# A change to a kernel

A Trainium2 kernel in Tile. Each change is traced through the code before it is run; then its result is given, and at the end why.

## The inputs

From the reference program:

~~~python
D_MODEL = 1024
BATCH = 1
SEQ = 256
DEPTH = 1
DN_HEADS = 8
DN_HEAD_DIM = 128
DN_WIDTH = DN_HEADS * DN_HEAD_DIM
DN_CONV = 5
CHUNK = 64
SC_WIDTH = D_MODEL
SC_CONV = 3
N_BRANCH = 2
IN_SIZES = (3 * DN_WIDTH, DN_WIDTH, 2 * DN_HEADS, 2 * DN_HEADS, 3 * SC_WIDTH, N_BRANCH * D_MODEL)
IN_WIDTH = sum(IN_SIZES)
N_EXPERTS = 32
TOP_K = 4
D_FF = D_MODEL
SWIGLU_LIMIT = 7.0
SWIGLU_ALPHA = 1.702
MOE_BLOCK = 256
EPS = 1e-6
kernel_name = "hybrid_gdn_shortconv_moe_adaln_encoder"
_drawn_inputs = setup_inputs
def setup_inputs(seed: int = 0) -> dict:
    key = jax.random.key(seed)
    ks = jax.random.split(key, 24)
    nrm = lambda k, shape, s: jax.random.normal(k, shape, jnp.float32) * s
    dt = jnp.exp(jax.random.uniform(ks[6], (DEPTH, 2, DN_HEADS), jnp.float32,
                                    math.log(1e-3), math.log(1e-1)))
    return {
        "x": nrm(ks[0], (BATCH, SEQ, D_MODEL), 1.0),
        "c": nrm(ks[1], (BATCH, D_MODEL), 1.0),
        "ada_w": nrm(ks[2], (DEPTH, D_MODEL, 6 * D_MODEL), 0.5 * D_MODEL ** -0.5),
        "ada_b": nrm(ks[3], (DEPTH, 6 * D_MODEL), 0.02),
        "norm1_w": 1.0 + nrm(ks[4], (DEPTH, D_MODEL), 0.02),
        "w_in": nrm(ks[5], (DEPTH, D_MODEL, IN_WIDTH), D_MODEL ** -0.5),
        "conv_qkv_w": nrm(ks[7], (DEPTH, DN_CONV, 3 * DN_WIDTH), DN_CONV ** -0.5),
        "a_log": jnp.log(jax.random.uniform(ks[8], (DEPTH, 2, DN_HEADS), jnp.float32, 1.0, 16.0)),
        "dt_bias": dt + jnp.log(-jnp.expm1(-dt)),
        "onorm_w": 1.0 + nrm(ks[9], (DEPTH, DN_HEAD_DIM), 0.02),
        "w_up_a": nrm(ks[10], (DEPTH, DN_WIDTH, D_MODEL), DN_WIDTH ** -0.5),
        "conv_sc_w": nrm(ks[11], (DEPTH, SC_CONV, SC_WIDTH), SC_CONV ** -0.5),
        "w_out_sc": nrm(ks[12], (DEPTH, SC_WIDTH, D_MODEL), SC_WIDTH ** -0.5),
        "w_o": nrm(ks[13], (DEPTH, D_MODEL, D_MODEL), D_MODEL ** -0.5),
        "norm2_w": 1.0 + nrm(ks[14], (DEPTH, D_MODEL), 0.02),
        "router_w": nrm(ks[15], (DEPTH, D_MODEL, N_EXPERTS), D_MODEL ** -0.5),
        "router_b": nrm(ks[16], (DEPTH, N_EXPERTS), 0.01),
        "moe_w1": nrm(ks[17], (DEPTH, N_EXPERTS, D_MODEL, 2 * D_FF), D_MODEL ** -0.5),
        "moe_b1": nrm(ks[18], (DEPTH, N_EXPERTS, 2 * D_FF), 0.01),
        "moe_w2": nrm(ks[19], (DEPTH, N_EXPERTS, D_FF, D_MODEL), D_FF ** -0.5),
        "moe_b2": nrm(ks[20], (DEPTH, N_EXPERTS, D_MODEL), 0.01),
        "final_norm_w": 1.0 + nrm(ks[21], (D_MODEL,), 0.02),
    }
def setup_inputs(seed=0):
    import zlib
    import numpy as np
    out = dict(_drawn_inputs(seed))
    spreads = {}
    factors = {'norm1_w': 4.619,
     'onorm_w': 63.264,
     'norm2_w': 80.808,
     'router_b': 156.96,
     'moe_b1': 200.0,
     'moe_b2': 200.0,
     'final_norm_w': 21.367}
    for name, (base, spread) in spreads.items():
        noise = np.random.default_rng([zlib.crc32(name.encode()), seed]).standard_normal(out[name].shape)
        drawn = base * np.exp(spread * noise) if base else spread * noise
        out[name] = __import__('jax').numpy.asarray(drawn.astype(out[name].dtype))
    for name, factor in factors.items():
        out[name] = (out[name] * factor).astype(out[name].dtype)
    return out
~~~

## The kernel

This version passes the check below. Parts that the changes do not touch are left out, as marked.

~~~python
from contextlib import ExitStack
import concourse.bass as bass
import concourse.tile as tile
from concourse import mybir
from concourse.bass import ds
from concourse._compat import with_exitstack
from concourse.masks import make_identity
FT = mybir.dt.float32
FR = mybir.dt.float32r
BF = mybir.dt.bfloat16
I32 = mybir.dt.int32
AF = mybir.ActivationFunctionType
# ... lines 13 to 43 left out
def encoder_block(ctx, tc, x, c, ada_w, ada_b, norm1_w, w_in, conv_qkv_w, a_log, dt_bias, onorm_w,
# ... lines 45 to 936 left out
    moe = ctx.enter_context(tc.tile_pool(name="moe", bufs=1))
# ... lines 938 to 942 left out
    h2h = moe.tile([128, 2, D], FR, name="h2h")
    h2l = moe.tile([128, 2, D], FR, name="h2l")
# ... lines 945 to 950 left out
    iota = moe.tile([128, 128], FT, name="iota")
    io = dict(channel_multiplier=0, allow_small_or_imprecise_dtypes=True)
    G.iota(iota, pattern=[[1, 128]], base=1, **io)
    capr = moe.tile([128, NE], FT, name="capr")
# ... lines 955 to 957 left out
    tri_s = moe.tile([128, 128], FT, name="tri_s")
    G.affine_select(out=tri_s, in_=one_f, pattern=[[1, 128]], compare_op=OP.is_gt, fill=0.0,
                    base=0, channel_multiplier=-1)
    ecol = moe.tile([128, 2], FT, name="ecol")
# ... lines 962 to 964 left out
    tgt = moe.tile([128, NQ, 4], FT, name="tgt")
# ... lines 966 to 968 left out
    erow = moe.tile([128, NE], FT, name="erow")
    G.iota(erow, pattern=[[1, NE]], base=0, **io)
    j32 = moe.tile([1, NE, 8], FT, name="j32")
    G.iota(j32, pattern=[[0, NE], [32, 8]], base=0, **io)
    b1c, gtf = rbox[3], rbox[4]
    b2c = moe.tile([128, 256], FT, name="b2c")
    fw = moe.tile([128, D], FT, name="fw")
    rks = moe.tile([128, 2, 2, NE], FT, name="rks")
    perm = moe.tile([128, NE], FT, name="perm")
    pidx_i = moe.tile([1, NE], I32, name="pidx_i")
    nov = moe.tile([1, NE + 1], I32, name="nov")
    sel4 = moe.tile([128, 2, 4, NE], FT, name="sel4")
    mr = moe.tile([128, 2, NE + 4], FT, name="mr")
    nmx = moe.tile([128, 2], FT, name="nmx")
    den = moe.tile([128, 2], FT, name="den")
    ex = moe.tile([128, 2, NE], FT, name="ex")
    gat = moe.tile([128, 2, 4, NE], FT, name="gat")
    rk = moe.tile([128, 2, NE], FT, name="rk")
    cnt = moe.tile([128, 1], FT, name="cnt")
    key = moe.tile([128, 3], FT, name="key")
    keyr = moe.tile([128, NE], FT, name="keyr")
    mx = [moe.tile([128, 8], FT, name=f"mx{t}") for t in range(2)]
# ... lines 991 to 1154 left out
                order.sort(key=lambda x: x[1])
            for ff, pa in order:
                f = f0 + ff
                for j in range(4):
                    i = PE.matmul(ys[pa][j * 32:(j + 1) * 32, 0:n], aT[:, pa, f, j * 32:(j + 1) * 32],
                                  w[own[4 * pa + j] // 2][:, own[4 * pa + j] % 2, ff, :], start=f == 0, stop=f == KT - 1,
                                  tile_position=(0, 32 * j), skip_group_check=True)
                    if nf > 2:
                        pin(i)
        ysb = []
        for pa in range(2):
            y = work.tile([128, 512], FT, name="ysb", tag="ysb", bufs=2)[:, 0:n]
            V.tensor_tensor(y, ys[pa][:, 0:n], gtf[:, c0:c0 + n], op=OP.mult)
            ysb.append(y)
        combine([gt[:, 0], gt[:, 1]], ysb, c0, n)
    def route_rest():
        for t in range(2):
            V.tensor_copy(sel4[:, t, 1:4], sel4[:, t, 0:1].to_broadcast([128, 3, NE]))
        p = misc()
        PE.matmul(p[:, 0:NE], one_f, sel4[:, 0, 1], start=True, stop=False, skip_group_check=True)
        PE.matmul(p[:, 0:NE], one_f, sel4[:, 1, 1], start=False, stop=True, skip_group_check=True)
        for t in range(2):
            PE.matmul(p[:, NE:NE + 1], sel4[:, t].rearrange("p b e -> p (b e)"), one_f[:, 0:1],
                      start=t == 0, stop=t == 1, skip_group_check=True)
        V.tensor_copy(cnt, p[:, NE:NE + 1])
        V.tensor_scalar(ecol[:, 1:2], ecol[:, 0:1], 4.0, None, op0=OP.is_ge)
        V.scalar_tensor_tensor(key[:, 0:1], cnt, 32.0, ecol[:, 0:1], op0=OP.mult, op1=OP.subtract)
        V.scalar_tensor_tensor(keyr, p[:, 0:NE], 32.0, erow, op0=OP.mult, op1=OP.subtract)
        V.tensor_scalar(keyr, keyr, key[:, 0:1], None, op0=OP.is_gt)
        V.tensor_reduce(key[:, 1:2], keyr[:, 4:NE], axis=mybir.AxisListType.X, op=OP.add)
        V.tensor_tensor(key[:, 1:2], key[:, 1:2], ecol[:, 1:2], op=OP.mult)
        V.tensor_scalar(key[:, 2:3], ecol[:, 0:1], 4.0, 0.0, op0=OP.subtract, op1=OP.min)
        V.tensor_tensor(key[:, 1:2], key[:, 1:2], key[:, 2:3], op=OP.add)
        V.tensor_scalar(perm, tgt.rearrange("p q m -> p (q m)"), key[:, 1:2], None, op0=OP.is_equal)
        for t in range(2):
            A.activation(ex[:, t], lg[:, t, 0:NE], AF.Exp, bias=nmx[:, t:t + 1])
            V.scalar_tensor_tensor(ex[:, t], ex[:, t], 1.0, sel[:, t], op0=OP.mult, op1=OP.mult,
                                   accum_out=den[:, t:t + 1])
        V.reciprocal(den, den)
        for t in range(2):
            V.tensor_scalar(gat[:, t], ex[:, t, None, :].to_broadcast([128, 4, NE]), den[:, t:t + 1], None, op0=OP.mult)
        p = misc()
        for t in range(2):
            PE.transpose(p[0:NE, t * 128:(t + 1) * 128], rk[:, t], ident)
            PE.transpose(p[:, (2 + t) * 128:(3 + t) * 128], gat[:, t].rearrange("p b e -> p (b e)"), ident)
        rT = work.tile([NE, 2, 128], FT, name="rT", tag="ysb", bufs=2)
        A.copy(rT, p[0:NE, 0:256].rearrange("p (t n) -> p t n", t=2))
        gT = work.tile([128, 2, 128], FT, name="gT", tag="ysb", bufs=2)
        A.copy(gT, p[:, 256:512].rearrange("p (t n) -> p t n", t=2))
        p = misc()
        for i, src in enumerate((rT, gT)):
            for t in range(2):
                PE.matmul(p[:, (2 * i + t) * NE:(2 * i + t + 1) * NE], src[0:NE, t], perm[0:NE], start=True, stop=True)
        V.tensor_copy(rks, p[:, 0:4 * NE].rearrange("p (i t e) -> p i t e", i=2, t=2))
        p = misc()
        PE.matmul(p[0:1, 0:NE], ecol[0:NE, 0:1], perm[0:NE], start=True, stop=True)
        PE.matmul(p[0:1, NE:2 * NE], cnt[0:NE], perm[0:NE], start=True, stop=True)
        V.tensor_copy(pidx_i, p[0:1, 0:NE])
        ex1 = moe.tile([1, NE], FT, name="ex1")
        V.tensor_tensor(ex1, p[0:1, NE:2 * NE], capr[0:1], op=OP.subtract)
        no = moe.tile([1, NE, 8], FT, name="no")
        V.tensor_tensor(no, ex1[:, :, None].to_broadcast([1, NE, 8]), j32, op=OP.is_gt)
        nof = moe.tile([1, NE + 1], FT, name="nof")
        V.tensor_reduce(nof[:, 0:NE], no, axis=mybir.AxisListType.X, op=OP.add)
        V.tensor_reduce(nof[:, NE:NE + 1], nof[:, 0:NE], axis=mybir.AxisListType.X, op=OP.add)
        V.tensor_copy(nov, nof)
        for b in range(4):
            bs = slice(32 * b, 32 * b + 32)
            V.tensor_tensor(b2c[bs], b2c[bs], gtf[bs, 256 * b:256 * b + 256], op=OP.mult)
        for t in range(2):
            for b in range(4):
                p = misc()
                PE.matmul(p[:, 0:256], gT[32 * b:32 * b + 32, t], b2c[32 * b:32 * b + 32], start=True, stop=True,
                          tile_position=(32 * b, 0), skip_group_check=True)
                xv = x1[:, t, b * 256:(b + 1) * 256]
                V.tensor_tensor(xv, xv, p[:, 0:256], op=OP.add)
    P0 = slots_of(0)
    xq = xq_tile()
    for k2 in range(1, 4):
        norm_cols(slice(256 * k2, 256 * k2 + 256))
# ... lines 1235 to 1242 stand in the diff
        o = ssf[:, t, i:i + 1]
        junk = work.tile([128, 512], FT, name="junk", tag="th" if eng == "a" else "u", bufs=1)[:, 0:n]
        if eng == "a":
            A.activation(junk, xv, AF.Square, accum_out=o)
        else:
            V.scalar_tensor_tensor(junk, xv, 1.0, xv, op0=OP.mult, op1=OP.mult, accum_out=o)
    def finish_part(xf, i, engs="aa"):
        cs = slice(PARTS[i][0], PARTS[i][0] + PARTS[i][1])
        for t in range(2):
            square(t, i, engs[t])
        for t in range(2):
            V.tensor_tensor(xf[:, t, cs], x1[:, t, cs], fw[:, cs], op=OP.mult)
    for q in range(NQ):
        regs = None
        if q:
            _, regs = nc.values_load_multi_w_load_instructions(
                pidx_i[0:1, 4 * q:4 * q + 4], engines=[mybir.EngineType.SP], min_val=0, max_val=NE - 1)
        aT = work.tile([128, 2, KT, 128], FT, name="aT", tag="aT", bufs=1)
        box = []
        def mid0():
            if q:
                box.append(gates_of(q))
            if q == 1:
                for h in range(2):
                    row = work.tile([128, 512], FT, name="row", tag="u", bufs=1)[0:1]
                    nc.sync.dma_start(row, bass.AP(tensor=final_norm_w.tensor, offset=final_norm_w.offset + 512 * h,
                                                   ap=[[D, 1], [1, 512]]))
                    p = misc()
                    PE.matmul(p, one_f[0:1], row, start=True, stop=True)
                    A.copy(fw[:, 512 * h:512 * h + 512], p)
        def mid1():
            to_ff(gs, 0, aT)
            if q + 1 < NQ:
                box.append(slots_of(q + 1))
        gs = w1_half(q, 0, xq, bsel, regs, mid0)
        if q == 0:
            route_rest()
            box.append(gates_of(0))
        gs = w1_half(q, 1, xq, bsel, regs, mid1)
        if q + 1 < NQ:
            xq = gather(box[1])
            bsel = bias_rows(q + 1)
        else:
            xf = work.tile([128, KT, QS], FT, name="XT", tag="XT", bufs=1).rearrange("p (t a) b -> p t (a b)", t=2)
        to_ff(gs, 1, aT)
        for i, (c0, n) in enumerate(PARTS if q == NQ - 1 else ((0, 512), (512, 512))):
            w2_cols(q, c0, n, aT, box[0], regs)
            if q == NQ - 1 and i < len(PARTS) - 1:
                finish_part(xf, i)
    n_over = nc.values_load(nov[0:1, NE:NE + 1], min_val=0, max_val=8 * NE)
    with tc.If(n_over > 0), tc.tile_pool(name="over", bufs=1) as ov:
        V.tensor_tensor(rks[:, 0], rks[:, 0], capr[:, None, :].to_broadcast([128, 2, NE]), op=OP.subtract)
        with tc.For_i(0, NE, 1) as cp:
            pq = ov.tile([128, 2], FT, name="pq")
            V.tensor_copy(pq, rks[:, 0, :, ds(cp, 1)].rearrange("p t e -> p (t e)"))
            gq = ov.tile([128, 2], FT, name="gq")
            V.tensor_copy(gq, rks[:, 1, :, ds(cp, 1)].rearrange("p t e -> p (t e)"))
            ohe = ov.tile([128, 1], FT, name="ohe")
            V.tensor_copy(ohe, perm[:, ds(cp, 1)])
            e = nc.values_load(pidx_i[0:1, ds(cp, 1)], min_val=0, max_val=NE - 1)
            nb = nc.values_load(nov[0:1, ds(cp, 1)], min_val=0, max_val=8)
            with tc.For_i(0, nb, 1) as b:
                Po = ov.tile([128, 2, 32], FT, name="Po")
                Pg = ov.tile([128, 2, 32], FT, name="Pg")
                for t in range(2):
                    V.tensor_scalar(Po[:, t], iota[:, 0:32], pq[:, t:t + 1], None, op0=OP.is_equal)
                    V.tensor_scalar(Pg[:, t], iota[:, 0:32], pq[:, t:t + 1], gq[:, t:t + 1],
                                    op0=OP.is_equal, op1=OP.mult)
                V.tensor_scalar(pq, pq, -32.0, None, op0=OP.add)
                xo = ov.tile([128, KT, 32], FT, name="xo")
                p = misc()
                for k in range(KT):
                    n = 0
                    for t in range(2):
                        for hx in (h2h, h2l):
                            PE.matmul(p[:, k * 32:(k + 1) * 32], hx[:, t, k * 128:(k + 1) * 128].bitcast(FT),
                                      Po[:, t], start=n == 0, stop=n == 3, skip_group_check=True)
                            n += 1
                    A.activation(xo[:, k], p[:, k * 32:(k + 1) * 32], AF.Identity, scale=afc[:, k:k + 1],
                                 bias=mod[:, 24 + k:25 + k])
# ... lines 1323 to 1356 left out
        for i in range(len(PARTS) - 1):
            finish_part(xf, i)
    finish_part(xf, len(PARTS) - 1, "av")
    ss3 = moe.tile([128, 2], FT, name="ss3")
    rs3 = moe.tile([128, 2], FT, name="rs3")
    V.tensor_reduce(ss3, ssf, axis=mybir.AxisListType.X, op=OP.add)
# ... lines 1363 to 1394 left out
~~~

## The check

Each version is built for the chip and then run in the instruction-level simulator with its race detector on. The run must end, and the outputs must be finite and agree with the reference within bounds. A version can fail by a data race, a semaphore race, a deadlock, NaN or inf, wrong values, a read of memory that it has not written, or a refusal by the build. The simulator fills memory that was never written with NaN and refuses most reads of bytes that still belong to an earlier tile. Tile gives a tile its slot at its first write; tiles of one tag take their slots in the order in which the code first writes them, while other ready work may be reordered; a deadlock over slots is found when the kernel is built. The race detector takes semaphore waits and drains, with what follows from them, as order. Queue order serves between TensorE's matmuls and transposes, except in the row-tile case below; on another engine it does not order a compute instruction's write after an earlier compute instruction's read, whatever the distance. It also counts as data races, when nothing orders them, two engines on one PSUM bank and 32-partition quadrant, reads included; two matmuls from different row tiles of one tiling mode into one bank and quadrant; and two Pool instructions in which different Q7 cores both read or both write the same 16 partitions, the cores being counted from each operand's start partition. A wait on an engine's compute instruction covers its earlier compute instructions. Most reads of SBUF or PSUM bytes last written under another tensor's name are refused, padding included.

## Change 1, to the kernel above

~~~diff
--- before.py
+++ after.py
@@ -1235,8 +1235,8 @@
     for k in range(2):
         gather_part(P0, xq, (k,))
     bsel = bias_rows(0)
-    PARTS = ((0, 512), (512, 256), (768, 128), (896, 128))
-    ssf = moe.tile([128, 2, 4], FT, name="ssf")
+    PARTS = ((0, 512), (512, 256), (768, 256))
+    ssf = moe.tile([128, 2, len(PARTS)], FT, name="ssf")
     def square(t, i, eng="a"):
         c0, n = PARTS[i]
         xv = x1[:, t, c0:c0 + n]
~~~

### Trace

1. The diff has one hunk with two lines. `PARTS` goes from four column ranges, (0,512), (512,256), (768,128), (896,128), to three, (0,512), (512,256), (768,256). `ssf` goes from `[128, 2, 4]` to `[128, 2, len(PARTS)]`, that is `[128, 2, 3]`, in pool `moe` with `bufs=1`. Touched through them: `square`, `finish_part`, the last-q call of `w2_cols`, tags `ysb`, `th`, `u`, the PSUM tiles `ys`, the `If` block, and the reduce into `ss3`.

2. Coverage of columns. 0..511, 512..767, 768..1023 add to 1024 = D. No column is missed or doubled. The old list covered the same range.

3. Writers of `ssf`. `o = ssf[:, t, i:i + 1]` is written by `square(t, i, ...)`. In the last q (NQ-1), the loop enumerates i = 0, 1, 2; `if q == NQ - 1 and i < len(PARTS) - 1` calls `finish_part` for i = 0 and 1. After the `If`, `finish_part(xf, len(PARTS) - 1, "av")` writes i = 2 for t = 0 on ScalarE and t = 1 on VectorE. All 2*3 columns are written before `V.tensor_reduce(ss3, ssf, axis=X)`. Had the width stayed 4, column 3 would be unwritten NaN; the new shape follows `len(PARTS)`, so this closes.

4. Shape of the reduce. `ss3` is `[128, 2]` and `ssf` is `[128, 2, 3]`; reduction along the innermost axis gives `[128, 2]`. The innermost count 3 is legal for a reduce, which runs at 1x only.

5. Is a 256-wide part legal in `w2_cols`? i = 1 already had n = 256 at c0 = 512. Now i = 2 has c0 = 768, n = 256. The matmul writes `ys[pa][j*32:(j+1)*32, 0:n]`, 256 fp32 = 1024 bytes of a 2048-byte bank. The weight operand is `w[own[...] // 2][:, own % 2, ff, :]`, whose last dimension must equal n. The weight loading and the choice of `nf` and `order` are in left-out lines, but they took n = 256 for part 1 and n = 512 and 128 for others. Does `nf` depend on n, so that weight tiles hold constant bytes? `if nf > 2: pin(i)` suggests that nf varies with n; n = 256 was exercised in either case.

6. Does any left-out line key on c0, such as `c0 == 896` or `n == 128`? The printed part of `w2_cols` has `start=f == 0, stop=f == KT - 1`, `gtf[:, c0:c0 + n]`, and `combine(..., c0, n)`. gtf at 768..1023 is in range of the 1024 columns used by `gtf[bs, 256 * b:256 * b + 256]`. Whether a prefetch or order list keys on the last parts is in the left-out lines and is not decided here.

7. Scratch tiles. `junk` and `ysb` are allocated `[128, 512]` and sliced `[:, 0:n]`; their slots do not change. In the final call, `junk` takes `th` for ScalarE and `u` for VectorE, each with 256 columns written and not read.

8. Slot order: one fewer `w2_cols` call in the last q removes two `ysb` tiles and one `th` pair. Could a rotation parity matter? The `xf` tile on `XT` is allocated before the loop. No printed line names a slot by number. `ys` tags are in left-out lines.

9. The `If` block: `for i in range(len(PARTS) - 1): finish_part(xf, i)` recomputes parts 0 and 1, since `x1` may change there. Part 2 is computed after the block. The recompute rewrites `ssf` columns 0 and 1 and xf 0..767. Consistent.

10. The tail, lines 1363 to 1394, is left out. It scales `xf` by `rs3` and stores. If it indexed `PARTS[3]` the build would raise an index error; a loop over `PARTS` or over t would not. The printed lines all use `len(PARTS)`, and the old constant 4 was only in `ssf`, which the diff replaced. No printed line reads `ssf[:, :, 3]`.

11. Races. Final `finish_part` runs `A.activation(junk, xv, AF.Square, accum_out=o)` and a VectorE write to a different column of `ssf`; the bytes are disjoint and both are tile-tracked before the reduce. In `finish_part`, `xf[:, t, cs]` for 768..1023 is written once by VectorE. PSUM: the last part's `ys` are drained by `V.tensor_tensor(y, ys[pa][:, 0:n], ...)` under dependency tracking, as for any n.

12. Space: `ssf` shrinks from 32 to 24 bytes per partition, so no growth arises there. Part 2 weights at n = 256 match what part 1 needs.

13. Forecast: the version is expected to pass. The riskiest new access is the reduce over all of `ssf`, closed by the `len(PARTS)` shape and by `finish_part(xf, len(PARTS) - 1, "av")`. The remaining risk is in the left-out weight and tail lines.

Verdict before the run: it passes the check (chance of passing: 90 in 100).

### Result

The version passed the check.

## Why change 1 passed

A near version read memory that it had not written, or went out of bounds:

~~~text
RuntimeError: Attempt to read data for sbuf tensor ssf_5068 (id: 551) accessed memory that's potentially conflicting with
  - dx_4816 (line 244, id: 500)
~~~

From that version to this one:

~~~diff
--- before.py
+++ after.py
@@ -1237,5 +1237,5 @@
     bsel = bias_rows(0)
     PARTS = ((0, 512), (512, 256), (768, 256))
-    ssf = moe.tile([128, 2, 4], FT, name="ssf")
+    ssf = moe.tile([128, 2, len(PARTS)], FT, name="ssf")
     def square(t, i, eng="a"):
         c0, n = PARTS[i]
~~~

The new `PARTS` has three ranges, 512 + 256 + 256 = 1024, so all columns are still covered once. The easiest place to break is `V.tensor_reduce(ss3, ssf, axis=mybir.AxisListType.X, op=OP.add)`, which reads every element of `ssf`. `square` writes only `ssf[:, t, i:i + 1]`: i = 0 and 1 in the last q, and i = 2 from `finish_part(xf, len(PARTS) - 1, "av")`, for both t. That is 6 elements per partition. `ssf = moe.tile([128, 2, len(PARTS)], FT, name="ssf")` makes the tile exactly 2 x 3 = 6 elements, so the reduce reads nothing that was not written.

The near version kept `[128, 2, 4]` with the same three parts. Index 3 for t = 0 and t = 1 then had no writer, 2 of 8 elements. The message names a read of `ssf_5068` over bytes conflicting with the earlier tile `dx_4816`; the reader is likely that reduce, the only printed read of the whole tile. The deciding rule comes from the check's text and the message: most reads of bytes last written under another tensor's name are refused, this one included. The versions differ only in that shape line. The 256-wide part itself was already in use as (512, 256), at another offset.

The trace in hindsight. The forecast was right. Step 3 decided it: it counted the writers of `ssf` and found the width tied to `len(PARTS)`. One statement there is false: with width 4, "column 3 would be unwritten NaN". Column 3 has no writer, but the near run was refused because those bytes still conflicted with `dx_4816`; no NaN was reported. Step 8 is false where it says that the `xf` tile on `XT` is allocated before the loop: `xf = work.tile([128, KT, QS], FT, name="XT", tag="XT", bufs=1)` stands inside `for q in range(NQ)`, in the `else` branch that the last q takes. Steps 5, 6, 8 and 10 rested partly on left-out lines of `w2_cols`, the weight loading and the tail; "It scales `xf` by `rs3`" is a guess. The pass settles, for the simulator only, that no left-out line executed on these inputs breaks on three parts. A run on the chip: not run.

To carry over. When a change shortens a list that indexes columns of a partial-sum tile, count the columns written against the tile's full width wherever a reduce reads the whole tile.
